# A change to a kernel

A Trainium2 kernel in raw Bass. Each change is traced through the code before it is run; then its result is given, and at the end why.

## The inputs

From the reference program:

~~~python
D_MODEL = 1024
BATCH = 1
SEQ = 512
DEPTH = 2
DEC_BATCH = 8
DEC_SEQ = 16
PAST_LEN = 512
CHUNK = 64
N_EVEN = (DEPTH + 1) // 2
N_ODD = DEPTH // 2
HEAD_DIM = 64
MIX_WIDTH = D_MODEL
FOX_WIDTH = MIX_WIDTH // 2
FOX_HEADS = FOX_WIDTH // HEAD_DIM
RW_WIDTH = MIX_WIDTH - FOX_WIDTH
RW_HEADS = RW_WIDTH // HEAD_DIM
W_LORA = 64
A_LORA = 64
G_LORA = 128
FOX_COLS = 3 * FOX_WIDTH + FOX_HEADS
RW_OFF_W = 3 * RW_WIDTH
RW_OFF_A = RW_OFF_W + W_LORA
RW_OFF_G = RW_OFF_A + A_LORA
RW_COLS = RW_OFF_G + G_LORA
EVEN_IN = FOX_COLS + RW_COLS
Q_BLOCK = 128
GM_CHUNK = 128
GM_GROUPS = 8
GM_WIDTH = D_MODEL
GM_GDIM = GM_WIDTH // GM_GROUPS
D_FF = 2816
FFN_RES_SCALE = 0.5
RMS_EPS = 1e-6
LN_EPS = 1e-5
GN_EPS = 64e-5
kernel_name = 'fox_rwkv7_gmlp_streaming_step'
~~~

The reference program's inputs, by name, type and shape:

~~~text
x_prompt: float32 [1, 512, 1024]
x_sample: float32 [8, 16, 1024]
cache_fox_k: float32 [1, 8, 512, 8, 64]
cache_fox_v: float32 [1, 8, 512, 8, 64]
cache_fox_logf: float32 [1, 8, 512, 8]
state_rwkv: float32 [1, 8, 8, 64, 64]
state_rwkv_shift: float32 [1, 8, 1, 1792]
norm_g: float32 [2, 6, 1024]
ffn_w_in: float32 [2, 2, 1024, 5632]
ffn_w_out: float32 [2, 2, 2816, 1024]
even_w_in: float32 [1, 1024, 3336]
fox_bf: float32 [1, 8]
rw_mu: float32 [1, 1792]
rw_w0: float32 [1, 512]
rw_w2: float32 [1, 64, 512]
rw_a0: float32 [1, 512]
rw_a2: float32 [1, 64, 512]
rw_g2: float32 [1, 128, 512]
rw_kk: float32 [1, 512]
rw_ka: float32 [1, 512]
rw_rk: float32 [1, 8, 64]
rw_ln_g: float32 [1, 512]
rw_ln_b: float32 [1, 512]
even_w_out: float32 [1, 1024, 1024]
gm_w_in: float32 [1, 1024, 2048]
gm_ln_g: float32 [1, 1024]
gm_ln_b: float32 [1, 1024]
gm_w_s: float32 [1, 8, 128, 128]
gm_b_s: float32 [1, 8, 128]
gm_w_out: float32 [1, 1024, 1024]
~~~

## The kernel

This version passes the check below. Parts that the changes do not touch are left out, as marked.

~~~python
import math
from contextlib import ExitStack
import concourse.bass as bass
from concourse import mybir
F32 = mybir.dt.float32
F32R = mybir.dt.float32r
ALU = mybir.AluOpType
ACT = mybir.ActivationFunctionType
AX = mybir.AxisListType.X
P = 128
D = 1024
KD = D // P
SEQ = 512
NSEQ, NEW = 8, 16
# ... lines 15 to 21 left out
FOXH, HEAD = 8, 64
# ... lines 23 to 115 left out
def build(nc, io):
    ctx = ExitStack()
    with ctx:
        def sb(name, shape, dt=F32):
            return ctx.enter_context(nc.sbuf_tensor(name, shape, dt))
        def sem(name):
            return ctx.enter_context(nc.semaphore(name))
# ... lines 123 to 131 left out
        pair_raw = [sb(f"pair_raw{i}", [P, KD, P]) for i in range(2)]
        with ExitStack() as states:
            state_raw, streams_state = (states.enter_context(nc.sbuf_tensor(n, [P, 4, NSEQ, HEAD], F32))
                                        for n in ("state_raw", "streams_state"))
# ... lines 136 to 157 left out
        with ExitStack() as ffn:
            hid_hi = ffn.enter_context(nc.sbuf_tensor("hid_hi", [P, FF_K, TOK], F32R))
            hid_lo = ffn.enter_context(nc.sbuf_tensor("hid_lo", [P, FF_K, TOK], F32R))
            silu = ffn.enter_context(nc.sbuf_tensor("silu", [P, 2, HALF], F32))
            hid = ffn.enter_context(nc.sbuf_tensor("hid", [P, 2, HALF], F32))
            with ExitStack() as in_ring:
                def rb(name, shape, dt=F32R):
                    return in_ring.enter_context(nc.sbuf_tensor(name, shape, dt))
                s12_hi, s12_lo = (rb(f"s12_{part}", [P, 2, KD // 2, P]) for part in ("hi", "lo"))
                s4_hi, s4_lo = (rb(f"s4_{part}", [P, KD // 2, P]) for part in ("hi", "lo"))
                ring_raw = [rb(f"ring_raw{c}", [P, KD, P], F32) for c in range(2)]
            for i in range(2, RING):
                row_hi.append(ffn.enter_context(nc.sbuf_tensor(f"row_hi{i}", [P, 512], F32R)))
                row_lo.append(ffn.enter_context(nc.sbuf_tensor(f"row_lo{i}", [P, 512], F32R)))
            fifth = ffn.enter_context(nc.sbuf_tensor("fifth", [P, HALF], F32))
        with ExitStack() as even:
            def eb(name, shape, dt=F32):
                return even.enter_context(nc.sbuf_tensor(name, shape, dt))
            rw = eb("rw", [P, 14, TOK])
            last_cols = eb("last_cols", [P, 14, 9])
            logf = eb("logf", [P, TT, FOXH])
            par = eb("par", [P, 42])
            with ExitStack() as fox:
                def fb(name, shape, dt=F32):
                    return fox.enter_context(nc.sbuf_tensor(name, shape, dt))
                qk = fb("qk", [P, 8, TOK])
                vtok = fb("vtok", [P, TT, FOXW])
                att_const = fb("att_const", [P, ATT_N])
                nmax = fb("nmax", [P, 8])
                esum, rsum = fb("esum", [P, 8]), fb("rsum", [P, 8])
                f_twice = fb("f_all_twice", [P, 4, 2 * NSEQ * FOXH])
                f_raw = f_twice[:, 0, 64:128].rearrange("p (k h) -> p k h", k=KD)
                sel_all = fb("sel_all", [P, NSEQ, P], F32R)
                f_hi, f_lo = (sel_all[:, i, 0:KD * FOXH].rearrange("p (k h) -> p k h", k=KD) for i in range(2))
                f_all = f_twice[:, :, 0:64]
                logf_all = fb("logf_all", [P, 2 * NSEQ * FOXH])
                f_tmp = fb("f_tmp", [P, TT, FOXH])
                bf_all = fb("bf_all", [P, FOXH])
                pair_cols = fb("pair_cols", [P, 8, P])
                q_blocks = pair_cols[:, :, :].rearrange("p b (k c) -> p b k c", k=4)
                c8_buf = fb("c8", [P, SEQ])
                k_new = c8_buf[:, :].rearrange("p (k c) -> p k c", k=4)
            with ExitStack() as wkv:
                def wb(name, shape, dt=F32):
                    return wkv.enter_context(nc.sbuf_tensor(name, shape, dt))
                rw_const = wb("rw_const", [P, RWC_N - 2 * 512])
                lora_wa, lora_g = wb("lora_wa", [P, 512]), wb("lora_g", [P, 512])
                tanh_w, sig_g = wb("tanh_w", [P, P]), wb("sig_g", [P, P])
                thrk = wb("two_heads_rk", [P, 4, P])
                ar = [wb(f"ar{i}", [P, 4, 2, P]) for i in range(2)]
                state = [wb(f"state{i}", [P, 256]) for i in range(2)]
                p_end = [wb(f"p_end{i}", [P, 4 * NSEQ]) for i in range(2)]
                gate = [wb("gate0", [P, 512])]
                wb("to_rows_2_and_3", [P, 428])
                gB_odd, gate2, bonus2 = wb("gB_odd", [P, 8, P]), wb("gate2", [P, 512]), wb("bonus2", [P, 512])
                gate += [wb("gate1", [P, 512]), gate2]
                bonus = [wb("bonus0", [P, 512]), wb("bonus1", [P, 512]), bonus2]
                y_t, yc, ysq = (wb(n, [P, 512])[:, :] for n in ("y_t", "yc", "ysq"))
        with ExitStack() as odd:
            def ob(name, shape):
                return odd.enter_context(nc.sbuf_tensor(name, shape, F32))
            u_cols = ob("u_cols", [P, KD, TOK])
            ws, ws_t = ob("ws", [P, KD, P]), ob("ws_t", [P, KD, P])
            ws_new, ws_new_t = ob("ws_new", [P, KD, P]), ob("ws_new_t", [P, KD, P])
            ln_g, ln_b = ob("ln_g", [P, D]), ob("ln_b", [P, D])
            bs, bs_new = ob("bs", [1, KD, P]), ob("bs_new", [1, KD, P])
            ln_stat = ob("ln_stat", [P, 7, TT])
            gain_cols = ob("gain_cols", [P, KD])
        gated = [xn[i].rearrange("p (g t) -> p g t", t=P) for i in range(2)]
        f_rows, c8 = xn_buf[0:FOXH, 0:TOK], xn_buf[0:FOXH, D:D + SEQ]
        x_memory = nc.dram_tensor("x_memory", [TT, P, D], F32, kind="Internal").ap()
        c8_memory = nc.dram_tensor("forget_sums", [1, FOXH * SEQ], F32, kind="Internal").ap()
        att = {n: att_const[:, ATT_AT[n]] for n in ATT}
        tri_ones, tri_streams, causal = (att[n] for n in ("tri_ones", "tri_streams", "causal"))
        yflat = y[:, :, :].rearrange("p t d -> p (t d)")
        ktok = yflat[:, 0:TT * FOXW].rearrange("p (t c) -> p t c", c=FOXW)
        last_rows = yflat[0:9, 2560:2560 + 14 * P]
        prev = [norm_buf[:, D * i:D * i + 1 + TOK] for i in range(2)]
        c_rows = norm_buf[:, :].rearrange("p (h c) -> p h c", c=SEQ)
        prob = [[xn_buf[:, 1024 * i + 512 * h:1024 * i + 512 * h + 512] for h in range(2)] for i in range(2)]
        prob_t = [[pair_raw[h][:, 4 * i:4 * i + 4, :].rearrange("p k c -> p (k c)") for h in range(2)] for i in range(2)]
# ... lines 239 to 245 stand in the diff
        two_heads, eye, stream_rows = (rwc[n] for n in ("two_heads", "eye", "stream_rows"))
        def level_mask(lv):
            return rwc["levels"][:, (lv - 1) * HEAD:lv * HEAD]
        par_rows, shift_rows = f_twice[0:42, 3, :], logf_all[0:NSEQ * 14, :]
        mu_shift, mu_rest = c8_buf[:, 0:14 * NSEQ].rearrange("p (i s) -> p i s", s=NSEQ), c8_buf[:, P:P + 14]
        t0, t5, t1, t3, t6, t7, t8 = (yflat[:, 512 * i:512 * i + 512] for i in range(7))
        t2_prompt = yflat[:, 3584:4104].rearrange("p (n c) -> p n c", c=1 + HEAD)
        t2_streams = yflat[:, 4104:4648].rearrange("p (n c) -> p n c", c=1 + NEW)
        prompt_state = state[1]
        gB_even, gK = (norm_buf[:, D * i:D * i + D].rearrange("p (h c) -> p h c", h=8) for i in range(2))
        gB = [gB_even, gB_odd]
        q_inv, t_inv, y1, lt_even = (norm_buf[:, 512 * i:512 * i + 512] for i in range(4, 8))
        lt_m = [lt_even, lt_odd]
        b_tok, k_tok, v_tok, a_tok = (xn_buf[:, 512 * i:512 * i + 512] for i in range(4))
        raw0, raw1 = (pair_raw[i][:, :, :].rearrange("p k c -> p (k c)") for i in range(2))
        G, u_tok, bT, kT = raw0[:, 0:512], raw0[:, 512:1024], raw1[:, 0:512], raw1[:, 512:1024]
        u_state, y_state = t0, t1
        rwflat = rw[:, :, :].rearrange("p i c -> p (i c)")
        state_out = rwflat[:, 0:2048].rearrange("p (j s k) -> p j s k", j=4, s=NSEQ)
        spread_u, spread_v = (rwflat[:, 4096 + 2048 * i:6144 + 2048 * i].rearrange("p (h s v) -> p h s v", h=8, s=4)
                              for i in range(2))
        ps = ctx.enter_context(nc.psum_tensor("ps", [P, 8, 512], F32))
        s_x = [sem(f"x{t}_loaded") for t in range(TT)]
        s_const = sem("constants_set")
        s_pair_raw = [sem("gate_raw"), sem("up_raw")]
        s_pair_hi = [sem("gate_hi"), sem("up_hi")]
        s_pair_lo = [sem("gate_lo"), sem("up_lo")]
        s_pair_mm = [sem("gate_products"), sem("up_products")]
        s_pair_read = [sem("gate_read"), sem("up_read")]
        s_hid_hi = sem("hid_hi_written")
        s_hid_lo = sem("hid_lo_written")
        s_row_raw = [sem("row_raw0"), sem("row_raw1")]
        s_row_hi = sem("row_hi_written")
        s_row_lo = sem("row_lo_written")
        s_row_mm = sem("row_products")
        s_out = sem("outputs_summed")
        s_evict = sem("outputs_read")
        s_gpost = sem("g_post_loaded")
        s_gpre = sem("g_pre_loaded")
        s_sq = [sem("post_squares"), sem("pre_squares")]
        s_rt = [sem("post_root"), sem("pre_root")]
        s_rc = [sem("post_reciprocal"), sem("pre_reciprocal")]
        s_yg = [sem("y_times_gain_low"), sem("y_times_gain_high")]
        s_bias = sem("root_bias")
        s_xnew = sem("x_updated")
        s_xn = sem("xn_written")
        s_tr = sem("xn_transposed")
        s_ahi = sem("act_hi_written")
        s_alo = sem("act_lo_written")
        s_store, s_rsp = sem("y_stored"), sem("prompt_state_stored")
        s_f_raw, s_f_hi, s_f_split, s_f_mm = (sem(n) for n in ("f_raw_loaded", "f_hi_written", "f_split", "f_products"))
        s_att_const, s_z, s_fa, s_logf = (sem(n) for n in ("att_const_loaded", "f_logits", "f_functions", "logf_done"))
        s_last, s_kt, s_kt_read = (sem(n) for n in ("last_cols_copied", "k_turned", "k_read"))
        s_mu0, s_mu, s_mx = sem("prev_zeroed"), sem("mu_rest_set"), [sem(f"prev{i}_scaled") for i in range(2)]
        s_c, s_c8, s_c8_stored, s_cr = (sem(n) for n in ("c_summed", "c8_copied", "c8_stored", "c_rows_loaded"))
        s_sc, s_bs, s_ex, s_rs, s_mask, s_nd, s_np = (sem(n) for n in (
            "scores", "scores_with_bias", "exponentials", "row_sum_inverse", "diagonal_masked", "first_head_normalised",
            "second_head_normalised"))
        s_pt, s_pta, s_ptd, s_o, s_oh, s_ol = (sem(n) for n in (
            "prob_turned", "prob_t_by_act", "prob_t_by_dve", "fox_out", "fox_hi", "fox_lo"))
        s_rwc, s_parl, s_par, s_st = (sem(n) for n in ("rw_loaded", "rw_rows_loaded", "rw_parameters", "states_loaded"))
        s_rwd, s_rwa, s_rwe, s_rwp = (sem(f"rw_{n}_steps") for n in ("dve", "act", "pe", "pool"))
        s_gm, s_ws0, s_wt, s_wt_read = (sem(n) for n in (
            "spatial_loaded", "ws_new_cleared", "spatial_turned", "spatial_read"))
        s_mean, s_vsq, s_vroot, s_vinv, s_offset, s_v, s_v_gain, s_v_new, s_new_v = (sem(n) for n in (
            "v_mean", "v_squares", "v_root", "v_inverse", "v_offset", "v_normalised", "new_v_times_gain", "new_v_done",
            "new_v_stored"))
        s_ffn_early = sem("ffn_early_rows_loaded")
        s_early, s_ub, s_ug, s_gu = (sem(n) for n in ("early_rows_loaded", "u_times_bias", "u_times_gain", "gain_part"))
        s_spatial, s_gated, s_ghi, s_glo = (sem(n) for n in ("spatial_products", "gated", "gated_hi", "gated_lo"))
        s_f_read, s_fall, s_call, s_callr = (sem(n) for n in (
            "f_rows_copied", "f_all_loaded", "c_all_summed", "c_all_read"))
        s_sel0, s_sel, s_qb0, s_qkn = (sem(n) for n in ("sel_all_cleared", "sel_all_set", "q_blocks_cleared", "qk_new_set"))
        s_chi, s_f_twice = sem("c_all_high"), sem("f_all_doubled")
        s_kc = [sem(f"k_cache{i}_loaded") for i in range(2)]
        s_vc = [sem(f"v_cache{i}_loaded") for i in range(2)]
        s_tk, s_kta, s_ktd = (sem(n) for n in ("cache_turned", "kt01_read", "kt23_read"))
        s_sc2, s_mn2, s_ex2, s_rs2, s_pt2, s_ptr2 = (sem(n + "2") for n in (
            "scores", "minimum", "exponentials", "row_sum_inverse", "prob_turned", "prob_t_read"))
        s_o2, s_on2, s_ot2, s_oh2, s_ol2 = (sem(n + "2") for n in (
# ... lines 326 to 339 left out
        def sp_pair(sp, n, src_of):
            for c in range(2):
                sp.wait_ge(s_pair_lo[c], n + 1)
                sp.dma_start(pair_raw[c][:, :, :], src_of(c)).then_inc(s_pair_raw[c], 16)
# ... lines 344 to 360 left out
        def act_split_pair(act, c, n):
            act.wait_ge(s_pair_raw[c], (n + 1) * 16)
            act.wait_ge(s_pair_mm[c], n + 1)
            act.activation(pair_hi[c][:, :, :], pair_raw[c][:, :, :], ACT.Copy).then_inc(s_pair_hi[c], 1)
        def dve_split_pair(dve, c, n):
            dve.wait_ge(s_pair_hi[c], n + 1)
            dve.tensor_tensor(pair_lo[c][:, :, :], pair_raw[c][:, :, :], pair_hi[c][:, :, :].bitcast(F32),
# ... lines 368 to 514 left out
        raw_slot = [ring_raw, pair_raw]
# ... lines 516 to 1221 left out
        def dve_even_in(dve):
# ... lines 1223 to 1263 left out
            def keys(t):
                dve.wait_ge(s_kt, t + 1)
                dve.tensor_copy(ktok[:, t, :], ps[:, 6 + t % 2, :]).then_inc(s_kt_read, 1)
            for j in range(NRW):
                n = n0 + NQK + j
                if j == 2:
                    keys(0)
                    keys(1)
                    dve.wait_ge(s_c, 1)
                    dve.tensor_copy(c8, ps[0:FOXH, 4, :]).then_inc(s_c8, 1)
                elif j == 3:
                    keys(2)
                    keys(3)
                elif j == 4:
                    keys(4)
# ... lines 1279 to 1321 left out
        def act_prompt(act):
# ... lines 1323 to 1331 left out
            def normalised(n):
                p, qt, kl, b = pstep(n)
                act.wait_ge(s_rs, n + 1)
                act.activation(prob[n % 2][1][:, 0:kl], prob[n % 2][1][:, 0:kl], ACT.Copy,
                               scale=rsum[:, b + 1:b + 2]).then_inc(s_np, 1)
# ... lines 1337 to 1355 left out
        def dve_prompt(dve):
# ... lines 1357 to 1367 left out
            def inverse(n):
# ... lines 1369 to 1373 left out
                dve.reciprocal(rsum[:, b:b + 2], esum[:, b:b + 2]).then_inc(s_rs, 1)
            def normalised(n):
                p, qt, kl, b = pstep(n)
                dve.wait_ge(s_rs, n + 1)
                dve.tensor_scalar(prob[n % 2][0][:, 0:kl], prob[n % 2][0][:, 0:kl], rsum[:, b:b + 1], None, ALU.mult)\
# ... lines 1379 to 1403 left out
                if n >= 1:
                    outputs(n - 1)
        def pool_prompt(pool):
            def mask(n):
                p, qt, kl, b = pstep(n)
                if n % 4:
                    pool.wait_ge(s_bs, 2 * n)
                block = c_rows[:, 2 * p:2 * p + 2, qt * P:kl]
                pool.tensor_tensor(block, block, causal.rearrange("p (o c) -> p o c", o=1).broadcast_to([P, 2, P]),
                                   ALU.add).then_inc(s_mask, 1)
            pool.wait_ge(s_att_const, 16)
            pool.wait_ge(s_cr, 16 * 4)
            for n in range(PSTEPS):
                mask(n)
            pool.wait_ge(s_fall, 16 * NSEQ)
            pool.tensor_copy(f_twice[:, :, 64:128], f_all).then_inc(s_f_twice, 1)
        def pe_prompt(pe):
            def scores(n):
                p, qt, kl, b = pstep(n)
                if n >= 2:
                    pe.wait_ge(s_bs, 2 * n - 2)
                for h in range(2):
                    rows = slice(64 * h, 64 * h + 64)
                    pe.matmul(ps[:, b + h, 0:kl], qk[rows, p, qt * P:(qt + 1) * P], qk[rows, 4 + p, 0:kl],
                              start=True, stop=True).then_inc(s_sc, 1)
            def turn(n):
                p, qt, kl, b = pstep(n)
                for h in range(2):
                    pe.wait_ge(s_np if h else s_nd, n + 1)
                    if n:
                        pe.wait_ge(s_ptd if h else s_pta, n)
                    for k in range(qt + 1):
                        mm = pe.transpose(ps[:, 4 + h, k * P:(k + 1) * P], prob[n % 2][h][:, k * P:(k + 1) * P],
                                          ident[:, :])
                    mm.then_inc(s_pt, 1)
            def outputs(n):
                p, qt, kl, b = pstep(n)
                pe.wait_ge(s_pta, n + 1)
                pe.wait_ge(s_ptd, n + 1)
                if n >= 2:
                    pe.wait_ge(s_ol, n - 1)
                for k in range(qt + 1):
                    for h in range(2):
                        mm = pe.matmul(ps[64 * h:64 * h + 64, 6 + n % 2, 0:P],
                                       vtok[:, k, p * P + 64 * h:p * P + 64 * h + 64],
                                       prob_t[n % 2][h][:, k * P:(k + 1) * P], start=(k == 0), stop=(k == qt))
                mm.then_inc(s_o, 1)
            pe.wait_ge(s_kt_read, TT + 2)
            scores(0)
            pe.wait_ge(s_evict, (before("even_in", 2) + 1) * TT + 1)
            scores(1)
            for n in range(PSTEPS + 1):
                if n + 2 < PSTEPS:
                    scores(n + 2)
                if n < PSTEPS:
                    turn(n)
                if n >= 1:
                    outputs(n - 1)
        flat = ps[:, :, :].rearrange("p b c -> p (b c)")
        def sp_streams(sp):
            sp.wait_ge(s_par, 1)
            for b in range(NSEQ):
                sp.dma_start(f_all[:, :, FOXH * b:FOXH * b + FOXH],
                             io["cache_fox_logf"][0, b].rearrange("(t p) h -> p t h", p=P)).then_inc(s_fall, 16)
            sp.wait_ge(s_store, sum(stores))
            sp.dma_start(new_mask, io["new_mask"].rearrange("p (b c) -> p b c", c=P)).then_inc(s_att_const, 16)
            def keys(b):
                if b >= 2:
                    sp.wait_ge(s_tk, 2 * (b - 1))
                sp.dma_start(k_cache[b % 2], io["cache_fox_k"][0, b].rearrange("(t p) h d -> p t (h d)", p=P))\
                  .then_inc(s_kc[b % 2], 16)
            def values(b):
                if b >= 2:
                    sp.wait_ge(s_o2, b - 1)
                sp.dma_start(v_cache[b % 2], io["cache_fox_v"][0, b].rearrange("(t p) h d -> p t (h d)", p=P))\
                  .then_inc(s_vc[b % 2], 16)
            keys(0)
            values(0)
            sp.wait_ge(s_bs, PSTEPS)
            keys(1)
# ... lines 1484 to 1494 stand in the diff
            def keys(b):
                pe.wait_ge(s_kc[b % 2], 16 * (b // 2 + 1))
                if b:
# ... lines 1498 to 1507 stand in the diff
                    if p % 2:
                        mm.then_inc(s_tk, 1)
            def forgets():
                pe.wait_ge(s_f_twice, 1)
                for k in range(4):
                    pe.matmul(ps[:, 6, k * P:SEQ], f_twice[:, k, :], tri_ones[:, 0:SEQ - k * P],
                              start=(k == 0), stop=(k == 3))
                for k in range(4):
                    pe.matmul(ps[:, 7, 0:P], f_twice[:, k, :], tri_ones[:, P:2 * P], start=(k == 0), stop=False)
                pe.matmul(ps[:, 7, 0:P], logf_all[:, :], tri_streams, start=False, stop=True)\
                  .then_inc(s_call, 1)
            def scores(b):
# ... lines 1520 to 1526 stand in the diff
                              start=True, stop=False, skip_group_check=True)
                pe.matmul(ps[:, 4, :], sel_all[:, b, :], c_all[:, 0:SEQ], start=False, stop=True, skip_group_check=True)
                pe.matmul(ps[:, 5, 0:P], sel_all[:, b, :], c_all[:, SEQ:TOK], start=False, stop=False,
                          skip_group_check=True)
                pe.matmul(ps[:, 5, 0:P], ident[:, :], new_mask[:, b, :], start=False, stop=True,
                          skip_group_check=True).then_inc(s_sc2, 1)
            def turn(b):
                pe.wait_ge(s_ex2, b + 1)
                if b:
                    pe.wait_ge(s_ptr2, b)
                    pe.wait_ge(s_ol2, b)
                for k in range(5):
                    mm = pe.transpose(flat[:, 6 * 512 + k * P:6 * 512 + (k + 1) * P], prob2[:, k * P:(k + 1) * P],
                                      ident[:, :])
                mm.then_inc(s_pt2, 1)
            def products(b):
                pe.wait_ge(s_ptr2, b + 1)
                pe.wait_ge(s_vc[b % 2], 16 * (b // 2 + 1))
# ... lines 1545 to 1551 stand in the diff
                pe.wait_ge(s_on2, b + 1)
                pe.transpose(ps[:, 7, P:2 * P], out2, ident[:, :]).then_inc(s_ot2, 1)
            pe.wait_ge(s_ol, PSTEPS)
            pe.wait_ge(s_att_const, 32)
            pe.wait_ge(s_sel, 2)
# ... lines 1557 to 1567 stand in the diff
                if b + 1 < NSEQ:
                    scores(b + 1)
                else:
                    pe.wait_ge(s_rwc, 16 * 6)
                    pe_lora_wa(pe, 0, step)
                products(b)
            pe_norm(pe, 0, step)
            turn_out(NSEQ - 1)
        def diagonal(buf, h, b):
            return buf[64 * h:64 * h + 64, 0:4, SEQ + NEW * b:SEQ + NEW * b + NEW]
        def products(h):
            return ps[64 * h:64 * h + 64, 7, P:2 * P].rearrange("p (a c) -> p a c", c=32)[:, :, NEW * h:NEW * h + NEW]
# ... lines 1580 to 1588 stand in the diff
                    act.wait_ge(s_pt2, b)
                act.activation(prob2[:, :], flat[:, 4 * 512:4 * 512 + TOK], ACT.Exp, bias=nmax[:, 0:1], scale=-1.0,
                               accum_out=esum[:, 0:1]).then_inc(s_ex2, 1)
            def turned(b):
                act.wait_ge(s_pt2, b + 1)
                if b:
                    act.wait_ge(s_o2, b)
                act.activation(prob_t2[:, :], flat[:, 6 * 512:6 * 512 + TOK], ACT.Copy).then_inc(s_ptr2, 1)
            def outputs(b):
                act.wait_ge(s_ot2, b + 1)
                act.activation(diagonal(act_hi, 0, b), products(0), ACT.Copy)
                act.activation(diagonal(act_hi, 1, b), products(1), ACT.Copy).then_inc(s_oh2, 1)
# ... lines 1601 to 1612 stand in the diff
                if b + 1 < NSEQ:
                    soft(b + 1)
            act_kk_square(act, 0, step)
            act_sigmoid(act, 0, step, 0)
            act_sigmoid(act, 0, step, 1)
            act_decays(act, 0, step)
            outputs(NSEQ - 1)
# ... lines 1620 to 1628 stand in the diff
                    dve.wait_ge(s_ex2, b)
                dve.tensor_reduce(nmax[:, 0:1], flat[:, 4 * 512:4 * 512 + TOK], AX, ALU.min).then_inc(s_mn2, 1)
            def scaled(b):
                dve.wait_ge(s_rs2, b + 1)
# ... lines 1633 to 1639 stand in the diff
                    dve.wait_ge(s_on2, b)
                dve.reciprocal(rsum[:, 0:1], esum[:, 0:1]).then_inc(s_rs2, 1)
            def outputs(b):
                dve.wait_ge(s_oh2, b + 1)
                for h in range(2):
                    ins = dve.tensor_tensor(diagonal(act_lo, h, b), products(h), diagonal(act_hi, h, b).bitcast(F32),
                                            ALU.subtract)
                ins.then_inc(s_ol2, 1)
            keys(0)
# ... lines 1649 to 1667 stand in the diff
                if b + 2 == NSEQ:
                    dve.memset(t2_prompt[:, :, 0:1], 1.0)
                    step(dve.memset(t2_streams[:, :, 0:1], 1.0), "pad")
                    dve_kkr(dve, 0, step)
                if b + 1 < NSEQ:
                    total(b + 1)
            dve_floor(dve, 0, step)
            dve_kmod(dve, 0, step)
            outputs(NSEQ - 1)
        def pool_fox_setup(pool):
            pool.wait_ge(s_logf, 1)
            pool.memset(sel_all[:, :, :].bitcast(F32), 0.0).then_inc(s_sel0, 1)
            pool.wait_ge(s_sel0, 1)
            sel = sel_all[:, :, :].rearrange("p b (h q) -> p b h q", q=NEW)
            pool.affine_select(out=sel, in_=sel, compare_op=ALU.not_equal, fill=1.0, base=0,
                               pattern=[[-FOXH, NSEQ], [-1, FOXH], [0, NEW]], channel_multiplier=1).then_inc(s_sel, 1)
            pool.wait_ge(s_sel, 1)
            pool.affine_select(out=sel, in_=sel, compare_op=ALU.not_equal, fill=1.0, base=-NSEQ * FOXH,
                               pattern=[[-FOXH, NSEQ], [-1, FOXH], [0, NEW]], channel_multiplier=1).then_inc(s_sel, 1)
            pool.wait_ge(s_sel, 2)
        def pool_streams(pool):
            for c in range(2):
                pool.wait_ge(s_pair_read[c], before("even_in", 0) + NQK + NRW + 1)
            pool.memset(q_blocks, 0.0).then_inc(s_qb0, 1)
            pool.wait_ge(s_qb0, 1)
            for h in range(2):
                rows = slice(64 * h, 64 * h + 64)
                for p in range(4):
                    pool.tensor_copy(q_blocks[rows, :, p, NEW * h:NEW * h + NEW],
                                     qk[rows, p, SEQ:TOK].rearrange("p (b q) -> p b q", q=NEW)).then_inc(s_qb0, 1)
            pool.wait_ge(s_qb0, 9)
            pool.wait_ge(s_logf, 1)
            pool.tensor_copy(logf_all[:, :].rearrange("p (b h) -> p b h", b=2 * NSEQ),
                             logf[:, 4:5, :].broadcast_to([P, 2 * NSEQ, FOXH]))
            pool.tensor_copy(k_new, qk[:, 4:8, SEQ:TOK]).then_inc(s_qkn, 1)
        F4 = lambda a: a.rearrange("p (k c) -> p k c", k=4)
        H8 = lambda a: a.rearrange("p (h c) -> p h c", h=8)
        def stretch(v, n, c):
            return v.rearrange("p (k o) -> p k o", o=1).broadcast_to([P, n, c])
        def same(v, n):
            return v.rearrange("p (o c) -> p o c", o=1).broadcast_to([P, n, v.shape[-1]])
        def head(j, h):
            return slice(P * j + HEAD * h, P * j + HEAD * h + HEAD)
        def part(n):
            return slice(HEAD * n, HEAD * n + HEAD)
        def turned(h, c):
            return c ^ h
        def columns_of(X):
            return slice(P * X, P * X + P)
        def mixed(X, a, b):
            return rw[:, a:b, columns_of(X)]
        def chunked(a, n):
            return a.rearrange("p k (n c) -> p k n c", n=n)
        def centred(X):
            return (t6, t7) if X == LAST else (yc, ysq)
        def decays(X):
            return (t2_streams, NSEQ) if X == TT - 1 else (t2_prompt, 2)
        def each_head():
            return [(j, h, 4 * h + j) for j in range(4) for h in range(2)]
        V, A, E, L = (step_counts(steps) for steps in (RW_DVE, RW_ACT, RW_PE, RW_POOL))
        def stepper(signal, steps, body):
            names = iter([n for n in steps[body if isinstance(body, str) else "prompt"]
                          if n[-1] != "-" or isinstance(body, str) or body >= n.count("-")])
            def step(ins, name):
                assert next(names) == name, name
                ins.then_inc(signal, 1)
            return step
        DECAY = 0.5 * math.exp(-0.5)
        LAST = TT - 1
        def sp_rwkv_loads(sp):
            sp.wait_ge(s_qkn, 1)
            sp.dma_start(rw_const[:, :], io["rw_const"][:, 0:RWC_N - 2 * 512]).then_inc(s_rwc, 16)
            sp.dma_start(reset_p, io["rw_const"][:, RWC_AT["reset_p"]]).then_inc(s_rwc, 16)
            sp.dma_start(reset_s, io["rw_const"][:, RWC_AT["reset_s"]]).then_inc(s_rwc, 16)
            sp.dma_start(lora_wa[0:64, :], io["rw_w2"][0]).then_inc(s_rwc, 16)
            sp.dma_start(lora_wa[64:128, :], io["rw_a2"][0]).then_inc(s_rwc, 16)
            sp.dma_start(lora_g[:, :], io["rw_g2"][0]).then_inc(s_rwc, 16)
        def sp_state_loads(sp, j):
            for h in range(2):
                sp.dma_start(state_raw[part(h), j, :, :], io["state_rwkv"][0, :, 2 * j + h].rearrange("s v k -> v s k"))\
# ... lines 1748 to 1900 left out
        def act_states_turn(act, j, step):
            act.wait_ge(s_rwe, E[f"ts{j}", -1])
            step(act.activation(streams_state[:, j, :, :], ps[:, j, :].rearrange("p (s v) -> p s v", s=NSEQ), ACT.Copy),
# ... lines 1904 to 1925 left out
        def pe_rwkv_first(pe, step):
# ... lines 1927 to 1932 left out
            pe.wait_ge(s_ol2, NSEQ)
# ... lines 1934 to 2041 left out
        def pe_chunk(pe, X, step, c):
# ... lines 2043 to 2069 left out
            for src, keys in ((v_tok, gK), (u_tok, gB[X % 2])):
                for j, h, hh in each_head():
                    mm = pe.matmul(ps[part(h), 6 + c, part(j)],
                                   src[part(c), head(j, h)] if src is v_tok else src[part(c), part(hh)],
                                   keys[part(c), hh, 64:128], start=False, stop=(j == 3 and src is u_tok),
# ... lines 2075 to 2118 left out
        def pe_rwkv_streams(pe):
# ... lines 2120 to 2143 left out
            for q in range(NSEQ):
                for j, h, hh in each_head():
                    at = 4 * 512 + 256 * j + 2 * NEW * q
                    mm = pe.matmul(flat[part(h), at:at + 2 * NEW], streams_state[part(h), j, q, :],
# ... lines 2148 to 2159 left out
            for src, keys in ((v_tok, gK), (u_tok, gB[X % 2])):
                for j, h, hh in each_head():
                    for c in range(2):
                        mm = pe.matmul(ps[part(h), 6 + c, part(j)],
                                       src[part(c), head(j, h)] if src is v_tok else src[part(c), part(hh)],
                                       keys[part(c), hh, 64:128], start=(j == 0 and src is v_tok),
# ... lines 2166 to 2192 left out
            def state_turn(j):
                pe.wait_ge(s_rwd, V[f"s{j}", X])
                for s in range(NSEQ):
                    for h in range(2):
                        mm = pe.matmul(ps[part(h), SO_BANK[j], part(s)], streams_state[part(h), j, s, :],
# ... lines 2198 to 2451 left out
        def dve_rwkv_streams(dve):
# ... lines 2453 to 2480 left out
            def state_add(j):
                S = streams_state[:, j, :, :]
# ... lines 2483 to 2562 left out
        def sp_mixer_out(sp, stage, w, load_next, first=0, last=OUT_N * KD, ahead=LOAD_AHEAD):
# ... lines 2564 to 3110 left out
~~~

## The check

Each version is built for the chip and then run in the instruction-level simulator with its race detector on. The run must end, and the outputs must be finite and agree with the reference within bounds. A version can fail by a data race, a semaphore race, a deadlock, NaN or inf, wrong values, a read of memory that it has not written, or a refusal by the build. The simulator fills memory that was never written with NaN and refuses most reads of bytes that still belong to an earlier tile. The race detector takes semaphore waits and drains, with what follows from them, as order. Queue order serves between TensorE's matmuls and transposes, except in the row-tile case below; on another engine it does not order a compute instruction's write after an earlier compute instruction's read, whatever the distance. It also counts as data races, when nothing orders them, two engines on one PSUM bank and 32-partition quadrant, reads included; two matmuls from different row tiles of one tiling mode into one bank and quadrant; and two Pool instructions in which different Q7 cores both read or both write the same 16 partitions, the cores being counted from each operand's start partition. A wait on an engine's compute instruction covers its earlier compute instructions. Most reads of SBUF or PSUM bytes last written under another tensor's name are refused, padding included.

## Change 1, to the kernel above

~~~diff
--- before.py
+++ after.py
@@ -239,7 +239,9 @@
         new_mask = yflat[:, 4096:5120].rearrange("p (b c) -> p b c", c=P)
         k_cache, v_cache = ([buf[:, 2048 * i:2048 * i + 2048].rearrange("p (a c) -> p a c", c=FOXW)
                              for buf in (yflat, norm_buf)] for i in range(2))
-        kt_cache = [pair_raw[i][:, :, :].rearrange("p (a k) c -> p a (k c)", a=2) for i in range(2)]
+        kt_even = [pair_raw[i][:, :, :].rearrange("p (a k) c -> p a (k c)", a=2) for i in range(2)]
+        kt_odd = [streams_state[:, 2 * i:2 * i + 2, :, :].rearrange("p a s v -> p a (s v)") for i in range(2)]
+        kt_cache = [kt_even, kt_odd]
         prob2, prob_t2 = xn_buf[:, 0:TOK], xn_buf[:, TOK:2 * TOK]
         c_all, out2 = act_hi[:, 4, :], xn_buf[:, 3 * TOK:3 * TOK + P]
         rwc = {n: rw_const[:, RWC_AT[n]] for n in RWC if "reset" not in n}
@@ -1484,11 +1486,13 @@
             sp.wait_ge(s_bs, 2 * PSTEPS)
             values(1)
             keys(2)
-            sp_rwkv_loads(sp)
+            keys(3)
             for b in range(2, NSEQ):
-                if b + 1 < NSEQ:
-                    keys(b + 1)
+                if b + 2 < NSEQ:
+                    keys(b + 2)
                 values(b)
+                if b == 3:
+                    sp_rwkv_loads(sp)
                 if 3 <= b < 7:
                     sp_state_loads(sp, b - 3)
         def pe_streams(pe, step):
@@ -1498,10 +1502,8 @@
                     pe.wait_ge(s_kta, b)
                     pe.wait_ge(s_ktd, b)
                 for p in range(4):
-                    if p == 2 and b >= 2:
-                        turn_out(b - 2)
-                    if p == 3 and b >= 2:
-                        pe.wait_ge(s_on2, b - 1)
+                    if p == 2 and b >= 3:
+                        turn_out(b - 3)
                     for k in range(4):
                         mm = pe.transpose(ps[:, p, k * P:(k + 1) * P], k_cache[b % 2][:, k, p * P:(p + 1) * P],
                                           ident[:, :])
@@ -1520,7 +1522,7 @@
                 pe.wait_ge(s_kta, b + 1)
                 pe.wait_ge(s_ktd, b + 1)
                 for p in range(4):
-                    pe.matmul(ps[32 * p:32 * p + 32, 4, :], q_blocks[:, b, p, :], kt_cache[p // 2][:, p % 2, :],
+                    pe.matmul(ps[32 * p:32 * p + 32, 4, :], q_blocks[:, b, p, :], kt_cache[b % 2][p // 2][:, p % 2, :],
                               start=True, stop=False, skip_group_check=True)
                 for p in range(4):
                     pe.matmul(ps[32 * p:32 * p + 32, 5, 0:P], q_blocks[:, b, p, :], k_new[:, p, :],
@@ -1534,7 +1536,6 @@
                 pe.wait_ge(s_ex2, b + 1)
                 if b:
                     pe.wait_ge(s_ptr2, b)
-                    pe.wait_ge(s_ol2, b)
                 for k in range(5):
                     mm = pe.transpose(flat[:, 6 * 512 + k * P:6 * 512 + (k + 1) * P], prob2[:, k * P:(k + 1) * P],
                                       ident[:, :])
@@ -1545,11 +1546,13 @@
                 for k in range(5):
                     for p in range(4):
                         v = v_cache[b % 2][:, k, p * P:(p + 1) * P] if k < 4 else vtok[:, 4, p * P:(p + 1) * P]
-                        mm = pe.matmul(ps[32 * p:32 * p + 32, 3, 0:P], prob_t2[:, k * P + p * 32:k * P + p * 32 + 32],
+                        mm = pe.matmul(ps[32 * p:32 * p + 32, 7, 2 * P:3 * P], prob_t2[:, k * P + p * 32:k * P + p * 32 + 32],
                                        v, start=(k == 0), stop=(k == 4), skip_group_check=True)
                 mm.then_inc(s_o2, 1)
             def turn_out(b):
                 pe.wait_ge(s_on2, b + 1)
+                if b:
+                    pe.wait_ge(s_ol2, b)
                 pe.transpose(ps[:, 7, P:2 * P], out2, ident[:, :]).then_inc(s_ot2, 1)
             pe.wait_ge(s_ol, PSTEPS)
             pe.wait_ge(s_att_const, 32)
@@ -1557,11 +1560,12 @@
             pe.wait_ge(s_qkn, 1)
             keys(0)
             forgets()
+            keys(1)
             pe.wait_ge(s_callr, 1)
             scores(0)
             for b in range(NSEQ):
-                if b + 1 < NSEQ:
-                    keys(b + 1)
+                if b + 2 < NSEQ:
+                    keys(b + 2)
                 else:
                     turn_out(b - 1)
                 turn(b)
@@ -1580,9 +1584,9 @@
         def act_streams(act, step):
             def keys(b):
                 act.wait_ge(s_tk, 2 * b + 1)
-                if b:
-                    act.wait_ge(s_sc2, b)
-                act.activation(kt_cache[0], ps[:, 0:2, :], ACT.Copy).then_inc(s_kta, 1)
+                if b >= 2:
+                    act.wait_ge(s_sc2, b - 1)
+                act.activation(kt_cache[b % 2][0], ps[:, 0:2, :], ACT.Copy).then_inc(s_kta, 1)
             def soft(b):
                 act.wait_ge(s_mn2, b + 1)
                 if b:
@@ -1601,12 +1605,13 @@
             keys(0)
             act.wait_ge(s_call, 1)
             act.activation(c_all, flat[:, 6 * 512:6 * 512 + TOK], ACT.Copy).then_inc(s_chi, 1)
+            keys(1)
             soft(0)
             for b in range(NSEQ):
+                if b + 2 < NSEQ:
+                    keys(b + 2)
                 if b:
                     outputs(b - 1)
-                if b + 1 < NSEQ:
-                    keys(b + 1)
                 turned(b)
                 if b + 2 == NSEQ:
                     act_tanhs(act, 0, step)
@@ -1620,9 +1625,9 @@
         def dve_streams(dve, step):
             def keys(b):
                 dve.wait_ge(s_tk, 2 * b + 2)
-                if b:
-                    dve.wait_ge(s_sc2, b)
-                dve.tensor_copy(kt_cache[1], ps[:, 2:4, :]).then_inc(s_ktd, 1)
+                if b >= 2:
+                    dve.wait_ge(s_sc2, b - 1)
+                dve.tensor_copy(kt_cache[b % 2][1], ps[:, 2:4, :]).then_inc(s_ktd, 1)
             def soft(b):
                 dve.wait_ge(s_sc2, b + 1)
                 if b:
@@ -1633,7 +1638,7 @@
                 dve.wait_ge(s_o2, b + 1)
                 if b:
                     dve.wait_ge(s_ot2, b)
-                dve.tensor_scalar(out2, ps[:, 3, 0:P], rsum[:, 0:1], None, ALU.mult).then_inc(s_on2, 1)
+                dve.tensor_scalar(out2, ps[:, 7, 2 * P:3 * P], rsum[:, 0:1], None, ALU.mult).then_inc(s_on2, 1)
             def total(b):
                 dve.wait_ge(s_ex2, b + 1)
                 if b:
@@ -1649,19 +1654,21 @@
             dve.wait_ge(s_chi, 1)
             dve.tensor_tensor(c_all[64:128, :], flat[64:128, 6 * 512:6 * 512 + TOK], c_all[64:128, :].bitcast(F32),
                               ALU.subtract).then_inc(s_callr, 1)
+            keys(1)
             soft(0)
             total(0)
             for b in range(NSEQ):
+                if b + 2 < NSEQ:
+                    keys(b + 2)
                 if b:
                     outputs(b - 1)
                 if b + 1 < NSEQ:
-                    keys(b + 1)
                     soft(b + 1)
                 else:
                     dve_sig_g(dve, 0, step)
                     dve_scan(dve, 0, step)
                 scaled(b)
-                if b == 4:
+                if b == 5:
                     dve.wait_ge(s_rwc, 16 * 6)
                     dve.memset(state[0][:, :], 0.0)
                     step(dve.tensor_tensor(thrk[:, :, :], same(two_heads, 4), stretch(p_rk, 4, P), ALU.mult), "thrk")
~~~

### Trace

1. The hunks, in order.
   - Buffers: `kt_cache` becomes two sets. `kt_even` is the old `pair_raw` view and `kt_odd` is a view of `streams_state`.
   - `sp_streams`: key loads run one stream further ahead, and `sp_rwkv_loads` moves to after `values(3)`.
   - PE `keys`: the inline `turn_out` becomes `turn_out(b - 3)`, and the `s_on2` wait at p == 3 goes.
   - PE `scores`: operand `kt_cache[b % 2]`.
   - PE `turn`: `pe.wait_ge(s_ol2, b)` is removed.
   - PE `products`: output moves from bank 3 to `ps[.., 7, 2 * P:3 * P]`.
   - PE `turn_out`: gains a wait on `s_ol2`.
   - PE main loop: `keys(1)` early, then `keys(b + 2)`.
   - ACT and DVE: `keys` shift likewise, with `s_sc2` waits of `b - 1`. `scaled` reads bank 7, and the DVE `s_rwc` wait moves from b == 4 to b == 5.

2. Shape and storage of `kt_odd`. `streams_state` is [128, 4, 8, 64], so `streams_state[:, 2 * i:2 * i + 2]` flattened is [128, 2, 512], equal to `kt_even[i]`. Both are F32.
   - Does anything else own those bytes at this time? `streams_state` sits in the `states` scope, whose neighbours in lines 136 to 157 are left out, so overlap cannot be settled here.
   - Under its own name it is written by ACT and DVE `keys(1)` before `scores(1)`, which waits `s_kta` and `s_ktd` at 2.
   - Its later writer, `act_states_turn`, waits on an `s_rwe` step of the PE. `pe_rwkv_first` follows `scores(7)` on that queue.
   - Nothing printed objects.

3. Could the SP and PE orders deadlock?
   - SP: `keys(2)` waits `s_tk` 2 and `keys(3)` waits 4. At b = 2, `keys(4)` waits `s_tk` 6 and `values(2)` waits `s_o2` 1. At b = 3, `keys(5)` waits 8 and `values(3)` waits `s_o2` 2. At b = 5, `keys(7)` waits 12 and `values(5)` waits `s_o2` 4. At b = 7, only `values(7)` remains, on `s_o2` 6.
   - PE: trip 0 does `keys(2)`, `turn(0)`, `scores(1)`, `products(0)`. Trip 3 does `keys(5)`, for which SP must have passed `values(2)`. That needs `s_o2` 1, from trip 0. Trip 5 does `keys(7)`, which needs SP past `values(4)`, that is `s_o2` 3, from trip 2.
   - The load of `rw_const` needs only `s_qkn`, and it precedes DVE's wait at b == 5 and PE's at b = 7.
   - No cycle appears.

4. Are all eight `turn_out` calls made, and can they proceed? Trips 1 to 5 call `keys(3)` to `keys(7)`, giving `turn_out(0)` to `turn_out(4)`. Trips 6 and 7 take the `else` with 5 and 6, and the tail does 7.
   - In trip 1, `turn_out(0)` waits `s_on2` 1, from DVE `scaled(0)` in trip 0.
   - In trip 2, `turn_out(1)` waits `s_on2` 2 and `s_ol2` 1, both from DVE trip 1.
   - DVE waits `s_tk` for `keys(b + 2)` only after having issued those. The progression is sound.

5. Is the reuse of the kt buffers ordered? ACT `keys(2)` overwrites `kt_even[0]` after `s_sc2` 1, and `keys(7)` overwrites `kt_odd[0]` after `s_sc2` 6, that is after `scores(5)`. Both match the set of the stream two before. The DVE side has the same counts. PE's rewrite of banks 0 to 3 in `keys(b)` waits `s_kta` and `s_ktd` at b, so both readers have finished. This closes.

6. Bank 7 now has more users. In `turn(b)`, `flat[:, 6 * 512 + k * P ...]` with k = 4 starts at 3584, which is bank 7, columns 0 to 127, all partitions. `turn_out` writes bank 7 columns 128 to 255, and `products` writes 256 to 383. The readers are ACT `turned` (0 to 127), ACT and DVE `outputs` (128 to 255) and DVE `scaled` (256 to 383). Different columns do not separate engines: the Trainium skill's PSUM page counts a collision by bank and 32-partition quadrant, disjoint columns included. Each pair therefore needs a wait.

7. Does the deleted `pe.wait_ge(s_ol2, b)` leave `turn(b)` ordered against `outputs(b - 1)`? Trip b = 1 in numbers.
   - PE runs `keys(3)`. At p == 2 `turn_out(0)` writes bank 7 and raises `s_ot2` to 1. The p = 2 and p = 3 transposes follow.
   - PE then runs `turn(1)`, with `pe.wait_ge(s_ex2, b + 1)` = 2 and `pe.wait_ge(s_ptr2, b)` = 1.
   - `s_ex2` 2 comes from ACT `soft(1)`, issued at the end of ACT trip 0. `s_ptr2` 1 comes from `turned(0)`, also in trip 0.
   - ACT trip 1 runs `keys(3)`, then `outputs(0)`: `act.wait_ge(s_ot2, 1)`, then two reads of `products(0)` and `products(1)` in bank 7, on partitions 0 to 63 and 64 to 127.
   - ACT's `outputs(0)` comes after both instructions that release `turn(1)`, so those waits do not cover it. In the other direction, `s_ot2` 1 precedes `turn(1)`, so ACT does not wait for it either.
   - The k = 4 transpose of `turn(1)` and ACT's reads thus touch bank 7 on all four quadrants with no order between them. The body of `turn` is fully printed, so no omitted wait sits there.

8. Does the new `s_ol2` wait in `turn_out` repair this? `turn_out(1)` waits `s_ol2` 1, but it stands in `keys(4)` of trip 2, after `turn(1)`. It only protects columns 128 to 255 from the next rewrite. The suspicion stands.

9. Other pairs on bank 7.
   - DVE `outputs(0)` reads after `s_oh2` 1, also in trip 1, and is likewise unordered with `turn(1)`.
   - ACT issues `turned(1)` right after `outputs(0)`. Its printed waits are `s_pt2` 2 and `s_o2` 1. It reads bank 7 columns 0 to 127 while DVE `outputs(0)` may still read columns 128 to 255. Reads against reads count too.
   - `products(1)` waits `s_ptr2` 2, which covers ACT's `outputs(0)` but not DVE's; its neighbouring `scores(2)` has omitted lines, so this one stays open.
   - `scaled(b)` reads after `s_o2`. On PE, `turn_out(b)` follows through `s_on2`. `turn(b + 1)` in trip b + 1 comes after a `turn_out(b)` that waits `s_on2` b + 1, so `scaled` itself is covered.

10. Operand legality: `scaled` is a VectorE read of PSUM as one tensor input, written to SBUF. The products keep the output partitions `32 * p`. No refusal is visible.

11. Weighing: buffers, counts and progress hold as far as printed. The bank 7 conflict of step 7 depends on no omitted line, and it lies first in trip 1, between PE `turn(1)` and ACT `outputs(0)`, because the wait that ordered them was removed. A detector working on semaphore order should report it whatever the timing. The forecast is a data race of the PSUM bank kind.

Verdict before the run: it fails with a data race (chance of passing: 4 in 100).

### Result

The version failed with a data race.

~~~text
PsumBankConflict: PSUM bank conflict (core 0): Activation READ(ps) and the earlier PE WRITE(ps) both use PSUM bank 7, partitions 0-31, and nothing orders them: the earlier instruction is PE instruction #4211 and engine Activation is only synchronized with PE instructions through #4198.
Prior Instruction I-13085 :  PE Matmult out=[dt.float32@ps_set+3584:[[4096, 128], [1, 128]]] in=[dt.float32@ident_set:[[128, 128], [1, 128]], dt.float32@xn_buf_set+512:[[2048, 128], [1, 128]]] start_tensor_calc=True stop_tensor_calc=True is_transpose=True tile_size=(128, 128) tile_position=(0, 0)  update:S[prob_turned2]++1
Current Instruction I-2703 : ACT Activation wait:S[products_turned2]>=1 out=[dt.float32r@act_hi_set+512:[[5120, 64], [640, 4], [1, 16]]] in=[dt.float32@ps_set+3712:[[4096, 64], [32, 4], [1, 16]], 0, 1, 0] func=ActivationFunctionType.Copy 
~~~

## Trying a fix

Step 7 found this fault: the write signalling `prob_turned2` at offset 3584 is the k = 4 transpose of `turn(1)`, and the ACT read at 3712, waiting `products_turned2` >= 1, is `outputs(0)`. The deleted `s_ol2` wait must return to `turn`; it also closes the pairs of step 9.

~~~diff
--- before.py
+++ after.py
@@ -1537,4 +1537,5 @@
                 if b:
                     pe.wait_ge(s_ptr2, b)
+                    pe.wait_ge(s_ol2, b)
                 for k in range(5):
                     mm = pe.transpose(flat[:, 6 * 512 + k * P:6 * 512 + (k + 1) * P], prob2[:, k * P:(k + 1) * P],
~~~

`s_ol2` at b follows DVE `outputs(b - 1)`, itself behind ACT's through `s_oh2`, so `turn(b)`, `turned(b)` and `products(b)` all come after both. No deadlock appears: `turn_out(b - 1)` precedes `turn(b)` in every trip from 1. The remaining risk is hidden: `scaled(7)` now reads bank 7 near `pe_norm`, whose lines are left out, and neighbours of `streams_state` are not printed. Passing is likely. Chance of passing: 82 in 100.

The patched version passed the check.

The pass confirms that the restored wait cures the fault and that progress, storage and `scaled(7)` beside `pe_norm` hold in the simulator; the patched version was not run on a chip. It gives up the overlap of `turn(b)` with `outputs(b - 1)`. The later `s_ol2` wait in `turn_out` is now redundant. By the code, waiting just before the k = 4 transpose would also do, as k = 0 to 3 write bank 6; no run tested that.

## Why change 1 failed

The rule is on the Trainium skill's PSUM page: two engines on one bank and quadrant need an order, disjoint columns included. Before the change, ACT outputs, `s_oh2`, DVE outputs, `s_ol2` and `turn` formed that chain. A chip is exposed too: if the accesses overlap, the page gives `PSUM_COLLISION`, status 1004 and wrong read data.

The trace in hindsight. The forecast of the trace was right, by the reported cause. Step 7 decided it.

Step 3, "needs only `s_qkn`": `sp_rwkv_loads` now also stands behind `values(3)`, which waits for `s_o2` 2. There is still no cycle.

Step 8, "only protects columns 128 to 255": a wait on the PE queue also holds every later PE instruction, `turn(2)` included. It misses `turn(1)`, as the step says.

Step 2 rested on left-out lines for the scope's neighbours and the `s_rwe` steps. The pass settles those doubts for the simulator only.

Step 9's pairs, ACT `turned(1)` or PE `products(1)` against DVE `outputs(0)`, are closed in the patched version: `turn(1)` there waits for `s_ol2` 1 first, and both others follow it. No run shows them in the failing version. The step is wrong that `scores(2)` has omitted lines: the kernel above and the diff print them. Its waits, `s_kta` 3 and `s_ktd` 3, come from trip 0, so by the printed code `products(1)` was unordered against DVE `outputs(0)` too.

To carry over. When a wait moves from one PSUM writer to another, list every access to that bank and quadrant between the old and new positions, whatever the columns, and check that each is still ordered against the other engines' reads and writes. Check also the accesses on other engines that were ordered only through the old wait, as ACT `turned(1)` was here against DVE `outputs(0)`.
